# A change to a kernel

A Trainium2 kernel in raw Bass. Each change is traced through the code before it is run; then its result is given, and at the end why.

## The inputs

From the reference program:

~~~python
D_MODEL = 2048
BATCH = 1
SEQ = 128
DEPTH = 1
DEC_BATCH = 1
DEC_SEQ = 256
PAST_LEN = 128
GRID_W = 64
HEAD_DIM = 128
D_MIX = D_MODEL
D_ATTN = D_MIX // 2
D_CONV = D_MIX - D_ATTN
N_HEADS = D_ATTN // HEAD_DIM
N_KV_HEADS = 2
GQA_GROUP = N_HEADS // N_KV_HEADS
D_KV = N_KV_HEADS * HEAD_DIM
CONV_WIDTH = 3
N_EXPERTS = 16
EC_CAPACITY_FACTOR = 2
D_FF_EXPERT = D_MODEL // 2
Q_BLOCK = 128
ROPE_THETA = 10000.0
RMS_EPS = 1e-6
D_IN_PROJ = D_ATTN + 2 * D_KV + 3 * D_CONV
N_MOD = 6
kernel_name = "hybrid_attn_shortconv_ec_moe_dit_step"
_drawn_inputs = setup_inputs
def setup_inputs(seed: int = 0) -> dict:
    key = jax.random.key(seed)
    ks = jax.random.split(key, 24)
    f32 = jnp.float32
    nrm = lambda k, shape, s: jax.random.normal(k, shape, f32) * s
    d_in_s = D_MODEL ** -0.5
    return {
        "x_prompt": nrm(ks[0], (BATCH, SEQ, D_MODEL), 1.0),
        "x_sample": nrm(ks[1], (DEC_BATCH, DEC_SEQ, D_MODEL), 1.0),
        "cache_k": nrm(ks[2], (DEC_BATCH, DEPTH, PAST_LEN, N_KV_HEADS, HEAD_DIM), 1.0),
        "cache_v": nrm(ks[3], (DEC_BATCH, DEPTH, PAST_LEN, N_KV_HEADS, HEAD_DIM), 1.0),
        "c": nrm(ks[4], (DEC_BATCH, D_MODEL), 1.0),
        "c_ctx": nrm(ks[5], (D_MODEL,), 1.0),
        "w_ada": nrm(ks[6], (DEPTH, D_MODEL, N_MOD * D_MODEL), 0.5 * d_in_s),
        "b_ada": nrm(ks[7], (DEPTH, N_MOD * D_MODEL), 0.02),
        "g_norm1": 1.0 + nrm(ks[8], (DEPTH, D_MODEL), 0.02),
        "w_in": nrm(ks[9], (DEPTH, D_MODEL, D_IN_PROJ), d_in_s),
        "g_q": 1.0 + nrm(ks[10], (DEPTH, HEAD_DIM), 0.02),
        "g_k": 1.0 + nrm(ks[11], (DEPTH, HEAD_DIM), 0.02),
        "conv_w": nrm(ks[12], (DEPTH, CONV_WIDTH, D_CONV), CONV_WIDTH ** -0.5),
        "g_attn_out": 1.0 + nrm(ks[13], (DEPTH, D_ATTN), 0.02),
        "g_conv_out": 1.0 + nrm(ks[14], (DEPTH, D_CONV), 0.02),
        "w_out": nrm(ks[15], (DEPTH, D_MIX, D_MODEL), D_MIX ** -0.5),
        "g_norm2": 1.0 + nrm(ks[16], (DEPTH, D_MODEL), 0.02),
        "w_router": nrm(ks[17], (DEPTH, D_MODEL, N_EXPERTS), d_in_s),
        "w_gate": nrm(ks[18], (DEPTH, N_EXPERTS, D_MODEL, D_FF_EXPERT), d_in_s),
        "w_up": nrm(ks[19], (DEPTH, N_EXPERTS, D_MODEL, D_FF_EXPERT), d_in_s),
        "w_down": nrm(ks[20], (DEPTH, N_EXPERTS, D_FF_EXPERT, D_MODEL), D_FF_EXPERT ** -0.5),
    }
def setup_inputs(seed=0):
    import zlib
    import numpy as np
    out = dict(_drawn_inputs(seed))
    spreads = {}
    factors = {'g_norm1': 2.997, 'g_q': 8.0, 'g_attn_out': 8.0, 'g_conv_out': 8.0, 'g_norm2': 8.0}
    for name, (base, spread) in spreads.items():
        noise = np.random.default_rng([zlib.crc32(name.encode()), seed]).standard_normal(out[name].shape)
        drawn = base * np.exp(spread * noise) if base else spread * noise
        out[name] = __import__('jax').numpy.asarray(drawn.astype(out[name].dtype))
    for name, factor in factors.items():
        out[name] = (out[name] * factor).astype(out[name].dtype)
    return out
~~~

## The kernel

This version passes the check below. Parts that the changes do not touch are left out, as marked.

~~~python
from contextlib import ExitStack
import numpy as np
import concourse.bass as bass
from concourse import mybir
F32 = mybir.dt.float32
F32R = mybir.dt.float32r
ALU = mybir.AluOpType
ACT = mybir.ActivationFunctionType
AX_X = mybir.AxisListType.X
P = 128
D = 2048
KC = D // P
T_CTX, T_LAT = 128, 256
T = T_CTX + T_LAT
NT = T // P
HD = 128
# ... lines 17 to 22 left out
D_KV = NKV * HD
N_MOD = 6
NE = 16
FF = D // 2
FC = FF // P
CAP_CTX, CAP_LAT = 2 * T_CTX // NE, 2 * T_LAT // NE
CAP = CAP_CTX + CAP_LAT
PAIRS = NE // 2
ES = 64
# ... lines 32 to 36 left out
SLOT = 4096
BLK = 512
UC = 256
# ... lines 40 to 42 left out
BANK = 512
COLS = [(0, T_CTX), (T_CTX, T)]
EVENTS = 4 * (KC + 1)
EVENTS_FRONT = EVENTS - 4
C_ID, C_ROPE, C_IOTA = 0, P, P + 256
C_OFF = C_IOTA + ES
# ... lines 49 to 51 left out
MATS = [("g", 0), ("u", 0), ("g", 1), ("d", 0), ("u", 1), ("d", 1)]
PER_PAIR = 2 * len(MATS)
RING = 8
# ... lines 55 to 61 stand in the diff
def build(nc, x_prompt, x_sample, cache_k, cache_v, c, c_ctx, w_ada, b_ada, g_norm1, w_in, g_q, g_k, conv_w,
          g_attn_out, g_conv_out, w_out, g_norm2, w_router, w_gate, w_up, w_down, consts,
          y_prompt, y_sample, state_k, state_v):
    with ExitStack() as ctx:
        def sb(name, shape):
            return ctx.enter_context(nc.sbuf_tensor(name, shape, F32))
        def sem(name):
            return ctx.enter_context(nc.semaphore(name))
# ... lines 70 to 72 left out
        ring = sb("ring", [P, RING, SLOT])
# ... lines 74 to 98 left out
        y_rows = x_rows
# ... lines 100 to 102 left out
        at = [0]
# ... lines 104 to 120 left out
        at[0] = cu_at = KC * T - 3 * T
# ... lines 122 to 130 left out
        mod_rows = [late[:, 4 * T:4 * T + BANK], kv_flat[:, 0:BANK]]
        ada_buf = [ring[:, 7, 0:D], ring[:, 7, D:2 * D]]
        sq2, ssum2 = sq, ssum[0]
        ident = sb("ident", [P, P])
        iota_off = sb("iota", [P, ES + 1])
        iota, rank_off = iota_off[:, 0:ES], iota_off[:, ES:ES + 1]
        early = sb("early", [P, 32 * KC + KC * NE + P + 256])
        cond = early[:, 0:32 * KC].rearrange("p (k n) -> p k n", k=KC)
# ... lines 139 to 146 stand in the diff
        shift_sum = mod_rows[0][:, KC * NE:KC * NE + NT * NE].rearrange("p (t e) -> p t e", t=NT)
        vecT = sb("vecT", [P, V_ALL])
        biasT = sb("biasT", [P, N_MOD * KC])
# ... lines 150 to 155 left out
        def moe_piece(n):
            moe_at[0] += n
            assert moe_at[0] <= KC * T
            return hid[:, moe_at[0] - n:moe_at[0]]
        xs = moe_piece(KC * PW).rearrange("p (k s) -> p k s", k=KC)
# ... lines 161 to 167 stand in the diff
        lg_parts = rt[:, 0:T]
        RT = 64
# ... lines 170 to 176 left out
        psum = ctx.enter_context(nc.psum_tensor("psum", [P, 8, BANK], F32))
        bank = [psum[:, i, :] for i in range(8)]
# ... lines 179 to 184 left out
        h_hi, h_parts_ready = sem("h_hi"), sem("h_parts_ready")
        normed, mix_hi, mix_pool = sem("normed"), sem("mix_hi"), sem("mix_pool")
# ... lines 187 to 193 stand in the diff
        sq_ready, sq_added, sums_done = sem("sq_ready"), sem("sq_added"), sem("sums_done")
        var_ready, std_ready, inv_ready = sem("var_ready"), sem("std_ready"), sem("inv_ready")
        gains_ready, mod_rows_out, mod_turned, mod_read = sem("gains_ready"), sem("mod_rows_out"), sem("mod_turned"), sem("mod_read")
# ... lines 197 to 209 left out
        logits_done, logits_out, logits_turned, shifted, exp2_done, aff_ready = sem("logits_done"), sem("logits_out"), sem("logits_turned"), sem("shifted"), sem("exp2_done"), sem("aff_ready")
        aff_turned, rank_ready, rank_turned, routed = sem("aff_turned"), sem("rank_ready"), sem("rank_turned"), sem("routed")
        rows_turned, rows_out = sem("rows_turned"), sem("rows_out")
        pick_ready, gathered, xs_ready, xs_scaled = sem("pick_ready"), sem("gathered"), sem("xs_ready"), sem("xs_scaled")
        give_ready, give_turned, giveT_ready = sem("give_ready"), sem("give_turned"), sem("giveT_ready")
        sil_ready, act_ready, act_turned, actT_ready = sem("sil_ready"), sem("act_ready"), sem("act_turned"), sem("actT_ready")
        y_out, y_last, sent, added = sem("y_out"), sem("y_last"), sem("sent"), sem("added")
        last_turned, last_out = sem("last_turned"), sem("last_out")
        dve_chain = sem("dve_chain")
        state_out, y_stored = sem("state_out"), sem("y_stored")
# ... lines 220 to 224 left out
        down_rows = w_down.rearrange("a e f d -> (a e f) d")
# ... lines 226 to 228 left out
        U_QKV = 2 * o_b // UC
        U_CONV = 2 * 3 * D_CONV // UC
        U_OUT = 2 * D // UC
# ... lines 232 to 239 stand in the diff
            def link(self, ins):
                self.n += 1
                ins.then_inc(self.s, 1)
                self.eng.wait_ge(self.s, self.n)
        block = ctx.enter_context(nc.Block())
        @block.sync
        def _(sp):
            for n in range(NT):
                src = x_prompt[0] if n == 0 else x_sample[0, (n - 1) * P:n * P, :]
                sp.dma_start(x_rows[:, n, :], src).then_inc(x_in[n], 16)
            sp.wait_ge(small_in, 16 * 11)
            for n in range(4):
                sp.dma_start(ring[:, n, :], ada_rows[n * P:(n + 1) * P, 0:SLOT]).then_inc(w_landed[n], 16)
            with sp.Fori(1, N_ADA1 // 4) as i:
                for n in range(4):
                    sp.wait_ge(w_used, 4 * i + (n - 3))
                    sp.dma_start(ring[:, n, :], ada_rows[bass.ds(i * 4 * P + n * P, P), 0:SLOT]).then_inc(w_landed[n], 16)
            def unit_load(u, src, half, col, more=0):
                if u >= RAW:
                    sp.wait_ge(lo_ready, more + (u - RAW + 1))
                elif u == RAW - 1:
                    sp.wait_ge(w_used, N_ADA1 - 2)
                elif u == 0:
                    sp.wait_ge(w_used, N_ADA1 - 3)
                sp.dma_start(raw_unit(u).rearrange("p (k n) -> p k n", n=UC), src[:, 8 * half:8 * half + 8, bass.ds(col, UC)])\
                    .then_inc(raw_landed[u % RAW], 16)
            def perm_move(m):
                sp.wait_ge(mod_rows_out, m + 1)
# ... lines 268 to 273 left out
            def conv_loads(i):
                for j in range(6):
                    unit_load(U_QKV + j, in_rows, j % 2, i * UC + (o_u, o_c, o_b)[j // 2], 6 * i)
            with sp.Fori(0, 2) as i:
                conv_loads(i)
            perm_move(3)
            with sp.Fori(2, D_CONV // UC) as i:
                conv_loads(i)
# ... lines 282 to 289 stand in the diff
                else:
                    src = (gate_rows if what == "g" else up_rows)[bass.ds(pair * 2 * D + e * D + part * 1024, 1024), :]\
                        .rearrange("(p k) n -> p k n", k=8)
                rows = src.shape[1]
# ... lines 294 to 306 stand in the diff
                    sp.wait_ge(ada_free, 2 + 64)
                if slot == 0:
                    sp.wait_ge(lo_ready, U_ALL)
                if slot == 1:
                    sp.wait_ge(unit_used, U_ALL - 1)
                if slot == 2:
                    sp.wait_ge(unit_used, U_ALL)
                if slot == 3:
                    sp.wait_ge(sums_done, 4)
                expert_load(0, WIDE_AT.index(slot // 2 * 2), slot % 2)
            for j in range(HALF_FIRST):
                sp.wait_ge(half_used, j + 1)
                expert_load(0, j + WIDE, 0)
                sp.wait_ge(moe_used, j + 1)
                expert_load(0, j + WIDE, 1)
            for j in range(HALF_FIRST, PER_PAIR):
                sp.wait_ge(moe_used, j + 1)
                expert_load((j + WIDE) // PER_PAIR, (j + WIDE) % PER_PAIR)
            with sp.Fori(1, PAIRS - 1) as i:
# ... lines 326 to 351 stand in the diff
            nc.gpsimd.memset(cond, 0.0).then_inc(ada_free, 1)
            pool.wait_ge(w_used, N_ADA1 - 2)
# ... lines 354 to 368 left out
        def _(pe):
            def mm(out, lhsT, rhs, start, stop):
                return nc.tensor.matmul(out, lhsT, rhs, start=start, stop=stop, skip_group_check=True)
            pe.wait_ge(small_in, 16 * 11)
            nc.tensor.transpose(bank[1][:, 0:V_ALL], vec_rows, ident[0:V_ALL, 0:V_ALL])
            nc.tensor.transpose(bank[2][:, 0:N_MOD * KC], bias_rows, ident[0:N_MOD * KC, 0:N_MOD * KC]).then_inc(vec_turned, 1)
            def turn_groups(groups, src, banks, done, free):
                for g in groups:
                    free(g)
                    for j in range(4):
                        last = nc.tensor.transpose(banks[g % len(banks)][:, j * P:(j + 1) * P], src(g, j), ident[:, :])
                    last.then_inc(done, 1)
# ... lines 381 to 396 left out
            for k in range(N_ADA1):
# ... lines 398 to 401 left out
                if k == 4:
                    pe.wait_ge(ada_free, 2)
                    pe.wait_ge(sq_added, KC)
                    mm(bank[3][:, 0:T], ones, ssum1, True, True).then_inc(sums_done, 1)
# ... lines 406 to 408 left out
            def event(n):
                m, k = 2 + n // (KC + 1), n % (KC + 1)
                if k < KC:
                    t = KC * (m - 2) + k
                    if k == 0 and m > 2:
                        pe.wait_ge(mod_read, m)
                    pe.wait_ge(ada_landed[t % 2], 16 * (t // 2 + 1))
                    ada(bank[0], k, ada_buf[t % 2], k == 0).then_inc(ada_free, 1)
                else:
                    pe.wait_ge(mod_rows_out, m + 1)
                    turn_mod(bank[0], mod_rows[0])
# ... lines 420 to 423 left out
            for u in range(U_QKV):
                b, half = u // 2, u % 2
# ... lines 426 to 503 left out
            for s in range(U_CONV):
# ... lines 505 to 527 left out
                if s == 21:
                    pe.wait_ge(osq_added, 2 * NH)
                    mm(bank[3][:, 0:T], ones, ssum[0], True, True).then_inc(sums_done, 1)
# ... lines 531 to 537 left out
            for n in range(4):
                b, half = OUT_UNITS[n]
                u = U_QKV + U_CONV + n
                pe.wait_ge(lo_ready, u + 1)
                for j in range(2):
                    if n == 0:
                        pe.wait_ge(conv_out, 23 + j)
                    last = half_chunk(u, j, half, mixed, mix_wait if b == 0 and j == 0 else None, FIRST_BANKS[2 * b + j])
# ... lines 546 to 549 left out
                    if n == 0 and j == 0:
                        pe.wait_ge(csq_added, CCH)
                        mm(bank[4][:, 0:T], ones, ssum[1], True, True).then_inc(sums_done, 1)
# ... lines 553 to 563 left out
            def router(chunks):
                for k in chunks:
                    j = 32 * (k % 4)
                    pe.wait_ge(x1_ready, k + 1)
                    for n, (lo, hi) in enumerate(COLS):
                        last = mm(bank[5 + n][j:j + NE, lo:hi], wr_gain3[n][:, k, :], xT[:, k, lo:hi], k < 4, k >= KC - 4)
                return last
            for b in range(2, U_OUT // 2):
                out_half(b, 0)
                if b == 6:
                    pe.wait_ge(router_ready, 1)
# ... lines 575 to 610 stand in the diff
            last.then_inc(rank_turned, 1)
            def gather_quarter(q):
                for kk in range(4):
                    k = 4 * q + kk
                    for t in range(NT):
                        last = mm(bank[4 + q][:, kk * PW:(kk + 1) * PW], h2_rows[:, t, k * P:(k + 1) * P],
                                  pick[:, t * PW:(t + 1) * PW], t == 0, t == NT - 1)
                last.then_inc(gathered, 1)
            def gather(i):
# ... lines 620 to 627 stand in the diff
                    k = 8 * part + kk
                    for half in range(2):
                        off = kk % 4 * FF + half * BLK
                        last = mm(bank[0 if what == "g" else 1][ES * half:ES * half + ES, :],
                                  xs[:, k, e * ES:(e + 1) * ES], ring[:, slot + sub, off:off + BLK], k == 0, k == KC - 1)
                return last
            def down(slot, e, part):
                for j in range(4):
                    rows = actT[:, j * P + part * ES:j * P + (part + 1) * ES]
                    for c in range(4):
                        row = ES * (c % 2 ^ e)
                        off = j % 2 * D + c * BLK
# ... lines 640 to 652 stand in the diff
                for j in range(4):
                    last = nc.tensor.transpose(bank[4][:, j * P:(j + 1) * P], act[:, j * P:(j + 1) * P], ident[:, :])
                last.then_inc(act_turned, 1)
                pe.wait_ge(giveT_ready, 2 * i + 2)
                pe.wait_ge(actT_ready, 2 * i + (e + 1))
# ... lines 658 to 665 stand in the diff
                        if e == 0 and not first:
                            pe.wait_ge(xs_ready, 4 * i + 4)
                        if not start:
                            pe.wait_ge(sil_ready, 2 * i + e)
# ... lines 670 to 676 stand in the diff
                            pe.wait_ge(added, 16 * i)
# ... lines 678 to 694 stand in the diff
                    else:
                        for sub in range(2):
                            if first and q < 2:
# ... lines 698 to 703 stand in the diff
                            last = up_or_gate(slot, what, e, part, sub)
                            if first and q < HALF_FIRST and sub == 0:
                                last.then_inc(half_used, 1)
                    last.then_inc(moe_used, 1)
                    if q == 3:
                        if not first:
                            pe.wait_ge(y_out, 2 * i)
                        else:
                            pe.wait_ge(mod_read, N_MOD)
                        if not first:
                            for k in range(KC):
                                if k >= 4:
                                    pe.wait_ge(added, 16 * i + (k - 19))
                                send_chunk(k, 4 + k % 4)
                        pe.wait_ge(give_ready, i + 1)
                        for n in range(2):
# ... lines 720 to 737 stand in the diff
            pe.wait_ge(pick_ready, 1)
            round_of(0, first=True)
# ... lines 740 to 746 stand in the diff
            def copy(out, in_):
                return nc.scalar.activation(out, in_, ACT.Copy)
            a.dma_start(ident[:, :], consts[:, C_ID:C_ID + P]).then_inc(small_in, 16)
            a.dma_start(rope, consts[:, C_ROPE:C_ROPE + 256]).then_inc(small_in, 16)
            a.dma_start(iota_off[:, :], consts[:, C_IOTA:C_IOTA + ES + 1]).then_inc(small_in, 16)
            for src, row, n in ((c, V_C, 16), (c_ctx.rearrange("(a d) -> a d", a=1), V_CTX, 16), (g_norm1, V_G1, 16),
                                (g_norm2, V_G2, 16), (g_attn_out, V_GA, AC), (g_conv_out, V_GC, CCH)):
                a.dma_start(vec_rows[row:row + n, :], src[0].rearrange("(k p) -> k p", p=P)).then_inc(small_in, 16)
# ... lines 755 to 777 left out
            def hi_part(u):
# ... lines 779 to 781 left out
                copy(w_part(u, 0), raw_unit(u)).then_inc(hi_ready, 1)
# ... lines 783 to 785 left out
            for k in range(1, KC, 2):
# ... lines 787 to 791 left out
                copy(hp[:, 0, k - 1, :], xhatT[:, k - 1, :]).then_inc(h_hi, 1)
                a.wait_ge(h_act, k // 2 + 1)
                copy(hp[:, 0, k, :], xhatT[:, k, :]).then_inc(h_hi, 1)
# ... lines 795 to 805 left out
            for u in range(U_QKV):
# ... lines 807 to 810 left out
                if u % 2:
                    b = u // 2
                    for t in range(NT):
# ... lines 814 to 817 left out
                        dst = kv_rows[:, t, (b - 4) * UC:(b - 3) * UC] if b >= 4 else q_rows[:, t, b * UC:(b + 1) * UC]
# ... lines 819 to 824 left out
            for s in range(U_CONV + 1):
# ... lines 826 to 873 left out
                if s == 22:
                    root(ssum[0])
                    a.wait_ge(state_out, 32)
                    for k in range(AC):
                        a.wait_ge(normed, k + 1)
                        copy(ap[:, 0, k, :], mixT[:, k, :]).then_inc(mix_hi, 1)
# ... lines 880 to 882 left out
            for k in range(CCH):
# ... lines 884 to 887 left out
                copy(cp[:, 0, k, :], mixT[:, AC + k, :]).then_inc(mix_hi, 1)
                if k == 1:
                    hi_part(U_QKV + U_CONV + 2)
            def sq2_chunk(c):
# ... lines 892 to 894 left out
                nc.scalar.activation(sq2[c % 2], xT[:, c, :], ACT.Square).then_inc(sq2_ready, 1)
# ... lines 896 to 900 left out
            a.wait_ge(logits_done, 1)
            copy(lg_parts[:, 0:T_CTX], bank[5][:, 0:T_CTX]).then_inc(logits_out, 1)
            root(rstd2)
            rows_banks = [bank[7], bank[1], bank[2], bank[5]]
            def rows_copy_out(groups):
                for g in groups:
                    a.wait_ge(rows_turned, g + 1)
                    part, half = g // NT // 2, g // NT % 2
                    nc.scalar.activation(h2_rows[:, g % NT, part * 1024:(part + 1) * 1024].rearrange("p (a b) -> p a b", a=8)[:, :, 64 * half:64 * half + 64],
                                         rows_banks[g % 4][:, :].rearrange("p (b a) -> p a b", a=8), ACT.Copy,
# ... lines 911 to 915 left out
            rows_copy_out(range(1, 12))
            def silu(i, e, first):
                a.wait_ge(moe_used, PER_PAIR * i + (2 + 4 * e))
                if not (first and e == 0):
# ... lines 920 to 927 stand in the diff
                last.then_inc(y_out, 1)
            def round_of(i, first=False, last_pair=False):
                silu(i, 0, first)
                for e in range(2):
# ... lines 932 to 957 stand in the diff
            tt, ts, stt = nc.vector.tensor_tensor, nc.vector.tensor_scalar, nc.vector.scalar_tensor_tensor
            copy = nc.vector.tensor_copy
            v.wait_ge(vec_turned, 1)
            copy(vecT[:, :], bank[1][:, 0:V_ALL])
            copy(biasT[:, :], bank[2][:, 0:N_MOD * KC]).then_inc(vec_ready, 1)
# ... lines 963 to 967 left out
            for k in range(KC):
                v.wait_ge(sq_ready, k + 1)
                if k == 0:
                    copy(ssum1, sq1[0]).then_inc(sq_added, 1)
                else:
                    v.wait_ge(sq_added, k)
                    tt(ssum1, ssum1, sq1[k % 2], ALU.add).then_inc(sq_added, 1)
            roots = [0]
            def invert_root(out, sums, n, done=None):
                roots[0] += 1
                ts(out, sums, 1.0 / n, EPS, ALU.mult, ALU.add).then_inc(var_ready, 1)
# ... lines 979 to 984 left out
            v.wait_ge(sums_done, 1)
# ... lines 986 to 993 left out
            def mod_out(m):
                v.wait_ge(mod_turned, m + 1)
                src = bank[(2, 3, 0, 0, 0, 2)[m]][:, :].rearrange("p (c j n) -> p j c n", c=4, j=4)
# ... lines 997 to 1001 left out
            def gains(which, scale_m, row):
                stt(gain[:, which, :, :], mod3[:, scale_m * KC:(scale_m + 1) * KC, :], 1.0,
                    vecT[:, row:row + KC].unsqueeze(2).to_broadcast([P, KC, 2]), ALU.add, ALU.mult).then_inc(gains_ready, 1)
                v.wait_ge(gains_ready, which + 1)
            v.wait_ge(w_used, N_ADA1)
            for m in range(2):
                copy(mod_rows[m], bank[m][:, :]).then_inc(mod_rows_out, 1)
# ... lines 1009 to 1025 left out
            def prep(b):
                src, g0 = (q_rows[:, :, b * UC:(b + 1) * UC], 0) if b < 4 else (kv_rows[:, :, 0:D_KV], HD)
                rows = src.rearrange("p t (h d) -> p t h d", d=HD)
# ... lines 1029 to 1032 left out
                squares = tmp[:, 0:NT * UC].rearrange("p (t h d) -> p t h d", t=NT, d=HD)
                sums = stat[:, 0:2 * NT]
# ... lines 1035 to 1082 left out
            def conv_chunk(b, j):
                src = bank[1 + j][:, 0:T]
# ... lines 1085 to 1169 left out
            def x1_chunk(c):
# ... lines 1171 to 1174 left out
                src = bank[FIRST_BANKS[c] if c < 4 else 1 + c % 2]
# ... lines 1176 to 1184 left out
            def router():
                gains(1, 4, V_G2)
                v.wait_ge(wr_in, 16)
                v.wait_ge(perm_moved, 16 * 16)
                v.wait_ge(vecs_in, 32)
                for m in range(2):
                    last = tt(perm_raw[:, m, :, :], perm_raw[:, m, :, :], perm_vec[:, m, :].unsqueeze(1).to_broadcast([P, 2, KC]), ALU.add)
                ch.link(last)
                stt(perm_raw[:, 1, :, :], perm_raw[:, 1, :, :], 1.0, perm_vec[:, 2, :].unsqueeze(1).to_broadcast([P, 2, KC]),
                    ALU.add, ALU.mult).then_inc(perm_ready, 1)
                for n in range(2):
                    tt(wr_gain3[n], wr, gain[:, 1, :, n:n + 1].to_broadcast([P, KC, NE]), ALU.mult)
                for n in range(2):
                    ch.link(tt(shift_prod.rearrange("p (k e) -> p k e", k=KC), wr,
                               mod3[:, 3 * KC:4 * KC, n:n + 1].to_broadcast([P, KC, NE]), ALU.mult))
                    ch.link(nc.vector.tensor_reduce(shift_sum[:, n, :], shift_prod.rearrange("p (k e) -> p e k", k=KC), AX_X, ALU.add))
                copy(shift_sum[:, 2, :], shift_sum[:, 1, :]).then_inc(router_ready, 1)
# ... lines 1202 to 1217 left out
            v.wait_ge(sums_done, 4)
            invert_root(rstd2, bank[4][:, 64:64 + NT], D, inv_ready)
            v.wait_ge(logits_turned, 1)
# ... lines 1221 to 1248 left out
            stt(rank, rank, rank_off[0:RT], mask, ALU.add, ALU.mult).then_inc(rank_ready, 1)
            v.wait_ge(rank_turned, 1)
            from_tiles(slotP, bank[4][:, P:P + 2 * RT].rearrange("p (h e) -> p h e", h=2)).then_inc(routed, 1)
            def make(i):
                six = [P, 6, ES]
                pick3 = pick.rearrange("p (a s) -> p a s", a=6)
                tt(pick3, slotP[:, bass.ds(6 * i, 6)].unsqueeze(2).to_broadcast(six),
                   iota.unsqueeze(1).to_broadcast(six), ALU.is_equal).then_inc(pick_ready, 1)
                v.wait_ge(pick_ready, i + 1)
                aff = affP[:, bass.ds(6 * i, 6)].rearrange("p (t e) -> p t e", e=2)
                by_tile = pick.rearrange("p (t e s) -> p t e s", t=NT, e=2)
                tt(give[:, :, 0:2 * ES].rearrange("p t (e s) -> p t e s", e=2), by_tile,
                   aff.unsqueeze(3).to_broadcast([P, NT, 2, ES]), ALU.mult)
                last = tt(give[:, :, 2 * ES:], by_tile[:, :, 0, :], aff[:, :, 0:1].to_broadcast([P, NT, ES]), ALU.mult)
                last.then_inc(give_ready, 1)
            def xs_out(i, quarters):
                v.wait_ge(perm_ready, 1)
                for q in quarters:
                    v.wait_ge(gathered, 4 * i + (q + 1))
                    src = bank[4 + q][:, :].rearrange("p (k e s) -> p k e s", k=4, e=2)
                    dst = xs[:, 4 * q:4 * q + 4, :].rearrange("p k (e s) -> p k e s", e=2)
                    for n, (lo, hi) in enumerate(((0, CAP_CTX), (CAP_CTX, ES))):
                        scale = perm_raw[:, 1, n, 4 * q:4 * q + 4].unsqueeze(2).unsqueeze(3).to_broadcast([P, 4, 2, hi - lo])
                        tt(dst[:, :, :, lo:hi], src[:, :, :, lo:hi], scale, ALU.mult).then_inc(xs_scaled, 1)
                    for n, (lo, hi) in enumerate(((0, CAP_CTX), (CAP_CTX, ES))):
                        shift = perm_raw[:, 0, n, 4 * q:4 * q + 4].unsqueeze(2).unsqueeze(3).to_broadcast([P, 4, 2, hi - lo])
                        v.wait_ge(xs_scaled, 8 * i + (2 * q + n + 1))
                        last = tt(dst[:, :, :, lo:hi], dst[:, :, :, lo:hi], shift, ALU.add)
                    last.then_inc(xs_ready, 1)
            def add(k, b):
                for n, (lo, hi) in enumerate(COLS):
                    last = stt(xT[:, k, lo:hi], bank[b][:, lo:hi], mod3[:, 5 * KC + k, n:n + 1], xT[:, k, lo:hi],
                               ALU.mult, ALU.add)
                last.then_inc(added, 1)
# ... lines 1283 to 1289 stand in the diff
                        if not first:
                            for k in range(KC):
                                v.wait_ge(sent, 16 * i + (k - 15))
                                add(k, 4 + k % 4)
                        if not last_pair:
                            v.wait_ge(give_turned, 2 * i + 2)
                            make(i + 1)
# ... lines 1297 to 1320 stand in the diff
    half = HD // 2
    inv = (np.float32(10000.0) ** (-np.arange(0, half, 2, dtype=np.float32) / np.float32(half))).astype(np.float32)
# ... lines 1323 to 1325 left out
    for n in range(T_LAT // P):
        rows = ang[n * P:(n + 1) * P]
# ... lines 1328 to 1350 left out
~~~

## The check

Each version is built for the chip and then run in the instruction-level simulator with its race detector on. The run must end, and the outputs must be finite and agree with the reference within bounds. A version can fail by a data race, a semaphore race, a deadlock, NaN or inf, wrong values, a read of memory that it has not written, or a refusal by the build. The simulator fills memory that was never written with NaN and refuses most reads of bytes that still belong to an earlier tile. The race detector takes semaphore waits and drains, with what follows from them, as order. Queue order serves between TensorE's matmuls and transposes, except in the row-tile case below; on another engine it does not order a compute instruction's write after an earlier compute instruction's read, whatever the distance. It also counts as data races, when nothing orders them, two engines on one PSUM bank and 32-partition quadrant, reads included; two matmuls from different row tiles of one tiling mode into one bank and quadrant; and two Pool instructions in which different Q7 cores both read or both write the same 16 partitions, the cores being counted from each operand's start partition. A wait on an engine's compute instruction covers its earlier compute instructions. Most reads of SBUF or PSUM bytes last written under another tensor's name are refused, padding included.

## Change 1, to the kernel above

~~~diff
--- before.py
+++ after.py
@@ -55,7 +55,10 @@
 WIDE = RING // 2
 LAST = PER_PAIR * (PAIRS - 1)
 FIRST_BANKS = [1, 2, 5, 6]
-LAST_BANKS = [2, 3, 0, 1]
+LAST_MATS = [("g", 0), ("u", 0), ("g", 1), ("u", 1)]
+TAIL = [(0, 512), (512, 512), (1024, 512), (1536, 256), (1792, 256)]
+TAIL_LOADS = [(0, 1024), (1024, 512), (1536, 256), (1792, 256)]
+TAIL_BANKS = [2, 3, 0, 1, 2]
 WIDE_AT = [4, 0, 2, 6]
 FIRST_LOADS = [4, 5, 6, 0, 1, 2, 3, 7]
 HALF_FIRST = WIDE
@@ -139,8 +142,9 @@
         wr = early[:, 32 * KC:32 * KC + KC * NE].rearrange("p (k e) -> p k e", k=KC)
         ones = early[:, 32 * KC + KC * NE:32 * KC + KC * NE + P]
         rope = early[:, 32 * KC + KC * NE + P:]
-        give = early[:, 0:9 * ES].rearrange("p (t s) -> p t s", t=NT)
-        pick = early[:, 9 * ES:15 * ES]
+        pick = early[:, 0:6 * ES]
+        actT1 = early[:, 0:BANK]
+        give = early[:, BANK:BANK + 9 * ES].rearrange("p (t s) -> p t s", t=NT)
         wr_gain = [rope, ssum[1][:, 0:KC * NE]]
         wr_gain3 = [w.rearrange("p (k e) -> p k e", k=KC) for w in wr_gain]
         shift_prod = mod_rows[0][:, 0:KC * NE]
@@ -161,7 +165,8 @@
         act = moe_piece(BANK)
         actT = moe_piece(BANK)
         rt_at = moe_at[0]
-        y_sb = [moe_piece(2 * BANK), moe_piece(2 * BANK)]
+        y_all = moe_piece(4 * BANK)
+        y_sb = [y_all[:, 0:2 * BANK], y_all[:, 2 * BANK:]]
         giveT = [moe_piece(T), moe_piece(T)]
         slotP, affP = moe_piece(6 * PAIRS), moe_piece(6 * PAIRS)
         rt = hid[:, rt_at:rt_at + 4 * BANK]
@@ -187,7 +192,7 @@
         ada_landed = [sem("ada_landed0"), sem("ada_landed1")]
         ada_free = sem("ada_free")
         moe_landed = [sem(f"moe_landed{n}") for n in range(WIDE)]
-        last_landed = [sem(f"last_landed{n}") for n in range(4)]
+        tail_landed = [sem(f"tail_landed{n}") for n in range(len(TAIL_LOADS))]
         moe_used, half_used = sem("moe_used"), sem("half_used")
         vec_turned, vec_ready, cond_ready = sem("vec_turned"), sem("vec_ready"), sem("cond_ready")
         x_turned, x_out_dve, x_out_act = sem("x_turned"), sem("x_out_dve"), sem("x_out_act")
@@ -232,8 +237,15 @@
         U_ALL = U_QKV + U_CONV + U_OUT
         OUT_UNITS = [(0, 0), (1, 0), (0, 1), (1, 1)] + [(b, half) for b in range(2, U_OUT // 2) for half in range(2)]
         DRAINED = [[], [], [0], [1, 2], [3]] + [[s - 1] for s in range(5, U_OUT + 1)]
-        def chunks_of(q):
-            return range(4 * q, 4 * q + 4)
+        def chunks_of(b):
+            first, width = TAIL[b]
+            return range(first // P, (first + width) // P)
+        def tail_slot(load, e):
+            first, width = TAIL_LOADS[load]
+            slot = WIDE_AT[e] if load == 0 else WIDE_AT[min(load + 1, WIDE - 1)]
+            flat = ring[:, slot:slot + 2, :].rearrange("p s n -> p (s n)")
+            at = (0, e * SLOT, e * SLOT // 2, SLOT + e * SLOT // 2)[load]
+            return flat[:, at:at + FC * width].rearrange("p (f n) -> p f n", f=FC)
         class Chain:
             def __init__(self, eng, s):
                 self.eng, self.s, self.n = eng, s, 0
@@ -282,8 +294,8 @@
             perm_move(4)
             for j, (b, half) in enumerate(OUT_UNITS):
                 unit_load(U_QKV + U_CONV + j, out_rows, half, b * UC)
-            def expert_load(pair, q, sub=None):
-                what, e = MATS[q // 2]
+            def expert_load(pair, q, sub=None, mats=MATS):
+                what, e = mats[q // 2]
                 part, slot = q % 2, WIDE_AT[q % WIDE]
                 if what == "d":
                     src = down_rows[bass.ds(pair * 2 * FF + e * FF + part * BLK, BLK), :].rearrange("(p j) n -> p j n", j=4)
@@ -294,13 +306,13 @@
                 dst = ring[:, slot:slot + 2, :].rearrange("p s n -> p (s n)").rearrange("p (k n) -> p k n", k=rows)
                 lo, hi = (0, rows) if sub is None else (sub * rows // 2, (sub + 1) * rows // 2)
                 sp.dma_start(dst[:, lo:hi, :], src[:, lo:hi, :]).then_inc(moe_landed[q % WIDE], 16)
-            def last_down_load(q, sub):
-                e, part, slot = MATS[q // 2][1], q % 2 * 2 + sub, WIDE_AT[q % WIDE] + sub
+            def tail_load(load, e):
+                col, width = TAIL_LOADS[load]
+                dst = tail_slot(load, e)
                 for half in range(2):
                     first = (PAIRS - 1) * 2 * FF + e * FF + half * BLK
-                    src = down_rows[first:first + BLK, part * BLK:(part + 1) * BLK].rearrange("(p j) n -> p j n", j=4)
-                    dst = ring[:, slot, half * 4 * BLK:(half + 1) * 4 * BLK].rearrange("p (j n) -> p j n", j=4)
-                    sp.dma_start(dst, src).then_inc(last_landed[part], 16)
+                    src = down_rows[first:first + BLK, col:col + width].rearrange("(p j) n -> p j n", j=4)
+                    sp.dma_start(dst[:, 4 * half:4 * half + 4, :], src).then_inc(tail_landed[load], 16)
             sp.wait_ge(unit_used, U_QKV + U_CONV)
             for slot in FIRST_LOADS:
                 if slot == 7:
@@ -326,26 +338,18 @@
                 for j in range(PER_PAIR):
                     sp.wait_ge(moe_used, PER_PAIR * i + (j + 1))
                     expert_load(i + (j + WIDE) // PER_PAIR, (j + WIDE) % PER_PAIR)
-            for j, used in ((0, 1), (1, 2)):
+            for j in range(WIDE):
+                sp.wait_ge(moe_used, LAST + j + 1)
+                expert_load(PAIRS - 1, j + WIDE, mats=LAST_MATS)
+            for load, e, used in ((0, 0, 5), (0, 1, 6), (1, 0, 7), (1, 1, 7), (2, 0, 8), (2, 1, 8), (3, 0, 8), (3, 1, 8)):
                 sp.wait_ge(moe_used, LAST + used)
-                expert_load(PAIRS - 1, j + WIDE)
-            for j, used in ((2, 3), (3, 4)):
-                sp.wait_ge(moe_used, LAST + used)
-                for sub in range(2):
-                    last_down_load(j + WIDE, sub)
-            for j, used in ((4, 5), (5, 6)):
-                sp.wait_ge(moe_used, LAST + used)
-                expert_load(PAIRS - 1, j + WIDE)
-            for j, used in ((6, 7), (7, 9)):
-                for sub in range(2):
-                    sp.wait_ge(moe_used, LAST + used + sub)
-                    last_down_load(j + WIDE, sub)
-            for q in range(4):
-                cols = slice(q * BLK, (q + 1) * BLK)
-                sp.wait_ge(last_out, NT * (q + 1))
+                tail_load(load, e)
+            for b, (col, width) in enumerate(TAIL):
+                cols = slice(col, col + width)
+                sp.wait_ge(last_out, NT * (b + 1))
                 sp.dma_start(y_prompt[0, :, cols], y_rows[:, 0, cols]).then_inc(y_stored, 16)
                 sp.dma_start(y_sample[0, :, cols].rearrange("(n p) d -> p n d", p=P), y_rows[:, 1:NT, cols]).then_inc(y_stored, 16)
-            sp.wait_ge(y_stored, 16 * 8)
+            sp.wait_ge(y_stored, 16 * 2 * len(TAIL))
         @block.gpsimd
         def _(pool):
             nc.gpsimd.memset(ones, 1.0).then_inc(ada_free, 1)
@@ -575,36 +579,37 @@
                     mm(bank[4][:, 0:NT * NE], ones, shift_sum.rearrange("p t e -> p (t e)"), True, True)
                     router(range(0, 10))
                 if b == 7:
-                    router(range(10, 13))
+                    router(range(10, 14))
                 out_half(b, 1)
             event(EVENTS_FRONT)
-            router(range(13, KC)).then_inc(logits_done, 1)
+            router(range(14, KC)).then_inc(logits_done, 1)
+            def sums(squares, n):
+                for t in range(NT):
+                    last = mm(bank[4][:, 64 + t:65 + t], squares[:, t * P:(t + 1) * P], ones[:, 0:1], n == 0 and t == 0, n == 2)
+                return last
             pe.wait_ge(sq2_added, KC - 2)
+            sums(ssum2, 0)
+            pe.wait_ge(logits_out, 2)
+            for t in range(NT):
+                last = nc.tensor.transpose(bank[3][:, t * P:(t + 1) * P], lg_parts[:, t * P:(t + 1) * P], ident[:, :])
+            last.then_inc(logits_turned, 1)
             pe.wait_ge(sq2_ready, KC)
-            for t in range(NT):
-                for n, squares in enumerate((ssum2, sq2[0], sq2[1])):
-                    last = mm(bank[4][:, 64 + t:65 + t], squares[:, t * P:(t + 1) * P], ones[:, 0:1], n == 0, n == 2)
-            last.then_inc(sums_done, 1)
+            sums(sq2[0], 1)
+            sums(sq2[1], 2).then_inc(sums_done, 1)
             rows_banks = [bank[7], bank[1], bank[2], bank[5]]
             def rows_free(g):
                 if g >= 4:
                     pe.wait_ge(rows_out, g - 3)
             def rows_src(g, j):
                 return xT[:, g // NT * 4 + j, g % NT * P:(g % NT + 1) * P]
-            turn_groups(range(3), rows_src, rows_banks, rows_turned, rows_free)
-            pe.wait_ge(logits_out, 2)
-            for t in range(NT):
-                last = nc.tensor.transpose(bank[3][:, t * P:(t + 1) * P], lg_parts[:, t * P:(t + 1) * P], ident[:, :])
-            last.then_inc(logits_turned, 1)
-            turn_groups(range(3, 5), rows_src, rows_banks, rows_turned, rows_free)
-            event(EVENTS_FRONT + 1)
+            turn_groups(range(4), rows_src, rows_banks, rows_turned, rows_free)
             pe.wait_ge(aff_ready, 1)
             for h in range(2):
                 last = nc.tensor.transpose(bank[3][0:RT, h * P:(h + 1) * P], aff2[:, h, :], ident[:, :])
             last.then_inc(aff_turned, 1)
-            turn_groups(range(5, 9), rows_src, rows_banks, rows_turned, rows_free)
-            event(EVENTS_FRONT + 2)
-            turn_groups(range(9, 12), rows_src, rows_banks, rows_turned, rows_free)
+            turn_groups(range(4, 8), rows_src, rows_banks, rows_turned, rows_free)
+            event(EVENTS_FRONT + 1)
+            turn_groups(range(8, 12), rows_src, rows_banks, rows_turned, rows_free)
             pe.wait_ge(rank_ready, 1)
             for h in range(2):
                 last = nc.tensor.transpose(bank[4][:, P + h * RT:P + (h + 1) * RT], rank[:, h * P:(h + 1) * P], ident[0:RT, 0:RT])
@@ -620,8 +625,8 @@
                 pe.wait_ge(pick_ready, i + 1)
                 for q in range(4):
                     gather_quarter(q)
-            def send_chunk(k, b, by_block=False):
-                n, o = (k // 2 % 2, k // 4 * UC + k % 2 * P) if by_block else (k // 4 % 2, k // 8 * BLK + k % 4 * P)
+            def send_chunk(k, b):
+                n, o = k // 4 % 2, k // 8 * BLK + k % 4 * P
                 mm(bank[b][:, 0:T], y_sb[n][:, o:o + P], giveT[n], True, True).then_inc(sent, 1)
             def up_or_gate(slot, what, e, part, sub):
                 for kk in range(4 * sub, 4 * sub + 4):
@@ -640,13 +645,15 @@
                         last = mm(bank[2 + c // 2][row:row + ES, :], rows, ring[:, slot + j // 2, off:off + BLK],
                                   part == 0 and j == 0, part == 1 and j == 3)
                 return last
-            def down_block(slot, e, part, out):
+            def down_tail(b, out):
+                first, width = TAIL[b]
+                load = max(n for n, (at, _) in enumerate(TAIL_LOADS) if at <= first)
+                at = first - TAIL_LOADS[load][0]
                 for f in range(FC):
-                    rows = actT[:, (f % 4) * P + (f // 4) * ES:(f % 4) * P + (f // 4 + 1) * ES]
-                    for half in range(2):
-                        off = (2 * f + half) * UC
-                        row = ES * (half ^ e)
-                        last = mm(out[row:row + ES, :], rows, ring[:, slot, off:off + UC], f == 0, f == FC - 1)
+                    for e, rows in enumerate((actT, actT1)):
+                        o = (f % 4) * P + (f // 4) * ES
+                        last = mm(out[ES * e:ES * e + ES, 0:width], rows[:, o:o + ES], tail_slot(load, e)[:, f, at:at + width],
+                                  f == 0, f == FC - 1)
                 return last
             def turn_act(i, e):
                 pe.wait_ge(act_ready, 2 * i + (e + 1))
@@ -658,8 +665,9 @@
             def landed(i, q, first):
                 pe.wait_ge(moe_landed[q % WIDE], 48 * i + (32 if first and q < WIDE else 16 * (q // WIDE + 3)))
             def round_of(i, first=False, last_pair=False):
-                for q in range(PER_PAIR):
-                    what, e = MATS[q // 2]
+                mats = LAST_MATS if last_pair else MATS
+                for q in range(2 * len(mats)):
+                    what, e = mats[q // 2]
                     part, slot = q % 2, WIDE_AT[q % WIDE]
                     start = first and e == 0
                     if part == 0 and what == "g":
@@ -670,7 +678,7 @@
                     if part == 0 and what == "u" and not start:
                         pe.wait_ge(act_ready, 2 * i + e)
                     if part == 0 and what == "d":
-                        if e == 1 and not last_pair:
+                        if e == 1:
                             gather(i + 1)
                             pe.wait_ge(xs_ready, 4 * i + 5)
                         if not first:
@@ -678,17 +686,6 @@
                         if not start:
                             pe.wait_ge(y_out, 2 * i + e)
                         turn_act(i, e)
-                    if last_pair and what == "d":
-                        for sub in range(2):
-                            block = 2 * part + sub
-                            pe.wait_ge(last_landed[block], 32 * (e + 1))
-                            out = bank[LAST_BANKS[block]][:, 0:UC] if e else bank[2 + block // 2][:, block % 2 * UC:(block % 2 + 1) * UC]
-                            down_block(slot + sub, e, block, out).then_inc(moe_used, 1)
-                            if e == 1:
-                                if block:
-                                    turn_result(block - 1)
-                                send_last(block)
-                        continue
                     landed(i, q, first)
                     if what == "d":
                         last = down(slot, e, part)
@@ -698,6 +695,8 @@
                                 for quarter in ([0, 1], [2], [3], [])[2 * q + sub]:
                                     gather_quarter(quarter)
                                 if q == 0 and sub == 0:
+                                    event(EVENTS_FRONT + 2)
+                                if q == 0 and sub == 1:
                                     pe.wait_ge(mod_rows_out, N_MOD)
                                     turn_mod(bank[2], act)
                                 pe.wait_ge(xs_ready, 2 * q + sub + 1)
@@ -720,18 +719,24 @@
                             for t in range(NT):
                                 last = nc.tensor.transpose(bank[2 + n][:, t * P:(t + 1) * P], give[:, t, n * ES:n * ES + P], ident[:, :])
                             last.then_inc(give_turned, 1)
-            def send_last(q):
-                pe.wait_ge(y_last, q + 1)
-                if q == 0:
-                    pe.wait_ge(y_out, 2 * PAIRS - 1)
-                for k, b in zip(chunks_of(q), [4, 5, 6, 7] if q == 0 else [7, 4, 5, 6]):
-                    if q and b < 7:
-                        pe.wait_ge(last_out, NT * (q - 1) + b - 3)
-                    send_chunk(k, b, by_block=True)
-            def turn_result(q):
-                pe.wait_ge(added, 16 * (PAIRS - 1) + 4 * (q + 1))
+                    if last_pair and q == 5:
+                        pe.wait_ge(added, 16 * i)
+                        turn_act(i, 0)
+                    if last_pair and q == 7:
+                        turn_act(i, 1)
+            def send_last(b):
+                pe.wait_ge(y_last, b + 1)
+                for n, k in enumerate(chunks_of(b)):
+                    to = (4, 5, 6, 7)[n] if b == 0 else (7, 4, 5, 6)[n]
+                    if b and to < 7:
+                        pe.wait_ge(last_out, NT * (b - 1) + to - 3)
+                    mm(bank[to][:, 0:T], y_all[:, k * P:(k + 1) * P], giveT[0], True, True).then_inc(sent, 1)
+            def turn_result(b):
+                pe.wait_ge(added, 16 * (PAIRS - 1) + chunks_of(b)[-1] + 1)
                 for t in range(NT):
-                    for j, k in enumerate(chunks_of(q)):
+                    if b:
+                        pe.wait_ge(last_out, NT * (b - 1) + t + 1)
+                    for j, k in enumerate(chunks_of(b)):
                         last = nc.tensor.transpose(bank[4 + t][:, j * P:(j + 1) * P], xT[:, k, t * P:(t + 1) * P], ident[:, :])
                     last.then_inc(last_turned, 1)
             pe.wait_ge(rows_out, 12)
@@ -740,7 +745,13 @@
             with pe.Fori(1, PAIRS - 1) as i:
                 round_of(i)
             round_of(PAIRS - 1, last_pair=True)
-            turn_result(3)
+            for b in range(len(TAIL)):
+                pe.wait_ge(tail_landed[max(b - 1, 0)], 64)
+                down_tail(b, bank[TAIL_BANKS[b]]).then_inc(moe_used, 1)
+                if b:
+                    turn_result(b - 1)
+                send_last(b)
+            turn_result(len(TAIL) - 1)
         @block.scalar
         def _(act_e):
             a = act_e
@@ -920,8 +931,8 @@
                     a.wait_ge(act_turned, 2 * i + e)
                 nc.scalar.activation(act.rearrange("p (a b) -> p a b", a=4), bank[0][:, :].rearrange("p (b a) -> p a b", a=4),
                                      ACT.Silu).then_inc(sil_ready, 1)
-            def rows_copy(i, e, last_pair=False):
-                a.wait_ge(moe_used, PER_PAIR * i + (10 if last_pair else 8 + 4 * e))
+            def rows_copy(i, e):
+                a.wait_ge(moe_used, PER_PAIR * i + (8 + 4 * e))
                 for half in range(2):
                     row = ES * (half ^ e)
                     last = copy(y_sb[half][row:row + ES, :].rearrange("p (b n) -> p b n", b=2), psum[row:row + ES, 2:4, :])
@@ -932,26 +943,24 @@
                     a.wait_ge(give_turned, 2 * i + (e + 1))
                     copy(giveT[e], bank[2 + e][:, 0:T]).then_inc(giveT_ready, 1)
                 silu(i, 1, first)
-                rows_copy(i, 0, last_pair)
                 if not last_pair:
+                    rows_copy(i, 0)
                     rows_copy(i, 1)
-            def result_out(q):
+            def result_out(b):
+                first, width = TAIL[b]
                 for t in range(NT):
-                    a.wait_ge(last_turned, NT * q + t + 1)
-                    copy(y_rows[:, t, q * BLK:(q + 1) * BLK], bank[4 + t][:, :]).then_inc(last_out, 1)
+                    a.wait_ge(last_turned, NT * b + t + 1)
+                    copy(y_rows[:, t, first:first + width], bank[4 + t][:, 0:width]).then_inc(last_out, 1)
             round_of(0, first=True)
             with a.Fori(1, PAIRS - 1) as i:
                 round_of(i)
             round_of(PAIRS - 1, last_pair=True)
-            for q in range(4):
-                a.wait_ge(moe_used, LAST + 13 + q)
-                for half in range(2):
-                    row = ES * (half ^ 1)
-                    last = copy(y_sb[half][row:row + ES, q * UC:(q + 1) * UC], bank[LAST_BANKS[q]][row:row + ES, 0:UC])
-                last.then_inc(y_last, 1)
-                if q:
-                    result_out(q - 1)
-            result_out(3)
+            for b, (first, width) in enumerate(TAIL):
+                a.wait_ge(moe_used, LAST + 2 * len(LAST_MATS) + b + 1)
+                copy(y_all[:, first:first + width], bank[TAIL_BANKS[b]][:, 0:width]).then_inc(y_last, 1)
+                if b:
+                    result_out(b - 1)
+            result_out(len(TAIL) - 1)
         @block.vector
         def _(v):
             ch = Chain(v, dve_chain)
@@ -1283,7 +1292,7 @@
             def round_of(i, first=False, last_pair=False):
                 for e in range(2):
                     v.wait_ge(sil_ready, 2 * i + (e + 1))
-                    v.wait_ge(moe_used, PER_PAIR * i + (4 if e == 0 else 12 if last_pair else 10))
+                    v.wait_ge(moe_used, PER_PAIR * i + (4 if e == 0 else 8 if last_pair else 10))
                     by_row = act.rearrange("p (a b) -> p a b", a=4)
                     tt(by_row, bank[1][:, :].rearrange("p (b a) -> p a b", a=4), by_row, ALU.mult).then_inc(act_ready, 1)
                     if e == 0:
@@ -1297,24 +1306,25 @@
                     elif not last_pair:
                         xs_out(i + 1, range(3))
                     v.wait_ge(act_turned, 2 * i + (e + 1))
-                    copy(actT, bank[4][:, :]).then_inc(actT_ready, 1)
+                    copy(actT1 if last_pair and e else actT, bank[4][:, :]).then_inc(actT_ready, 1)
                     if e and not last_pair:
                         xs_out(i + 1, range(3, 4))
             v.wait_ge(routed, 1)
             v.wait_ge(rows_out, 12)
+            make(0)
+            xs_out(0, range(2))
             v.wait_ge(ada_free, 2 + 64)
-            make(0)
             copy(act, bank[0][:, :]).then_inc(mod_rows_out, 1)
-            xs_out(0, range(4))
+            xs_out(0, range(2, 4))
             mod_out(N_MOD - 1)
             round_of(0, first=True)
             with v.Fori(1, PAIRS - 1) as i:
                 round_of(i)
             round_of(PAIRS - 1, last_pair=True)
-            for q in range(4):
-                for n, (k, b) in enumerate(zip(chunks_of(q), [4, 5, 6, 7] if q == 0 else [7, 4, 5, 6])):
-                    v.wait_ge(sent, 16 * (PAIRS - 1) + 4 * q + n + 1)
-                    add(k, b)
+            for b in range(len(TAIL)):
+                for n, k in enumerate(chunks_of(b)):
+                    v.wait_ge(sent, 16 * (PAIRS - 1) + k + 1)
+                    add(k, (4, 5, 6, 7)[n] if b == 0 else (7, 4, 5, 6)[n])
 def constants():
     out = np.zeros((P, C_ALL), np.float32)
     out[:, C_ID:C_ID + P] = np.eye(P, dtype=np.float32)
~~~

### Trace

1. Hunks, in the diff's order.
- Constants: `LAST_BANKS` goes; `LAST_MATS`, `TAIL`, `TAIL_LOADS`, `TAIL_BANKS` come.
- `early` carving: `pick` to 0:384, `actT1` 0:512, `give` 512:1088.
- `y_all` replaces the two `y_sb` pieces as one of 4*BANK, with views into it.
- Semaphores: `last_landed` becomes `tail_landed[0..3]`.
- `chunks_of`, `tail_slot`: ring slots for the last pair's down weights.
- SP: `expert_load(mats=)`, `tail_load`, tail waits, stores over `TAIL`.
- PE front: router split 10..14 and 14..16; `sums` in bank 4 cols 64..66; logits transposes earlier; event 65 later; event 66 leaves this place.
- PE `send_chunk`, `down_tail`: banks 2, 3, 0, 1, 2.
- PE `round_of`: `mats`; first round gets `event(EVENTS_FRONT + 2)` at q 0, sub 0, and the `mod_rows_out` wait with `turn_mod` at q 0, sub 1.
- PE last pair: `turn_act` at q 5 and 7, `send_last`, `turn_result`, final loop.
- ACT: `rows_copy`, `result_out`, final loop.
- DVE: threshold 8, `actT1`, order of `make(0)`, `xs_out`, the `ada_free` wait and `copy(act, bank[0])`; final adds.

2. `early` holds 32*16 + 16*16 + 128 + 256 = 1152 columns: cond 0:512, wr 512:768, ones 768:896, rope 896:1152. `give` ends at 512 + 576 = 1088, inside it. Does `pick` land on cond while it is still wanted? `EVENTS_FRONT` = 4*17 - 4 = 64. Event 64 is 64 // 17 = 3, remainder 13, so m = 5, k = 13; events 65 and 66 are k = 14 and 15; event 67 would be the turn. Chunk k of cond is columns 32k to 32k+32, so k = 13..15 lie in 416:512, beyond 384. Chunks 0..11 were read on PE before `last.then_inc(rank_turned, 1)`, and DVE passes `v.wait_ge(rank_turned, 1)` before `make(0)`. The body of `ada` is left out; the name and the index k are what the printed lines give. Closed by that wait.

3. `give` covers wr, ones and part of rope. Their PE readers, `router` and `sums` among them, also precede `rank_turned`; wr is otherwise read by DVE in `router()`, and its links order those reads. Closed by the same wait.

4. `sums`: only n = 0, t = 0 starts in bank 4. By the Trainium skill's PSUM page, a starting matmul clears the bits of the whole bank in the quadrants written, so t = 1 and 2 then overwrite on clear bits and n = 1, 2 add. No other start in bank 4 comes between; the logits transposes go to bank 3. The values hold. The earlier readers of bank 4's shift columns are in lines left out.

5. Router 10..14 at b = 7: chunk 13 comes from b = 6, whose `out_half(6, 1)` was issued before; `x1_ready` 14 can arrive. Chunks 14 and 15 wait until after `out_half(7, 1)`. `k >= KC - 4` still stops the four row groups at k = 12..15. Closes.

6. Now the move of event 66. PE, first round, q = 0: `MATS[0]` is ("g", 0), so `start` is true and the waits under `not first` and `not start` are skipped. Then by hand:
- sub 0: `gather_quarter(0)`, `gather_quarter(1)` into banks 4 and 5.
- sub 0: `event(66)`: m = 5, k = 15, waits `ada_landed`, then `ada(bank[0], k, ...)` adds the last of the m = 5 sums into bank 0 and raises `ada_free` to 2 + 64.
- sub 0: `pe.wait_ge(xs_ready, 1)`.
- sub 0: `up_or_gate(slot, "g", 0, 0, 0)`, k = 0..3, output `bank[0][ES*half:...]`, start at k = 0.
- sub 1: `gather_quarter(2)`, then `pe.wait_ge(mod_rows_out, N_MOD)` and `turn_mod(bank[2], act)`.

7. DVE, same stretch: `make(0)`; `xs_out(0, range(2))`, which raises `xs_ready` to 1 and then 2; `v.wait_ge(ada_free, 2 + 64)`; `copy(act, bank[0][:, :]).then_inc(mod_rows_out, 1)`; `xs_out(0, range(2, 4))`.
Question: does anything hold the gate matmuls of sub 0 behind this copy? The wait PE does hold is `xs_ready` >= 1. That increment belongs to quarter 0's last `tt`, issued before quarter 1's work and before the copy. So it says nothing about the copy. The wait that covers the copy, `mod_rows_out` >= 6, stands under `q == 0 and sub == 1`, after the sub 0 gate matmuls.

8. Might the `up_or_gate` of sub 0 go to another bank? Its line reads `bank[0 if what == "g" else 1]`, with rows 0:64 and 64:128 over 512 columns: all of bank 0, all four quadrants. The copy reads `bank[0][:, :]`. The overlap is complete. The printed hunk runs straight from `pe.wait_ge(xs_ready, 2 * q + sub + 1)` to `last = up_or_gate(...)`, so no left-out line stands between them.
Might weight arrival order it? `landed(0, 0, True)` waits on a DMA only, and SP's loads for the first pair wait on events of the output projection, `sums_done` and the like, not on `mod_rows_out` 6. No.

9. Before the change, the `mod_rows_out` wait stood at sub 0 and all ada events preceded the first round, so the copy came first. Now DVE's read of bank 0 and PE's writes to bank 0 are unordered. The PSUM page calls a TensorE write against a VectorE read in one bank and quadrant a collision, and the check counts it as a race. The data are also at risk: a gate matmul with start overwrites the sixth modulation row before it is saved.

10. Timing only decides the data: after `xs_ready` 1, DVE still has four `tt` of quarter 1 ahead of the copy, while PE can start the gate at once. The unordered pair exists on any schedule.

11. Remaining places. `tail_slot`: load 0 fills slot pairs 4 and 0 with 8*1024 = 8192 words; load 1 pair 2 at 0 and 4096; load 2 pair 6 at 0 and 2048; load 3 pair 6 at 4096 and 6144. All end within 8192. The load waits 5, 6, 7 and 8 match the last readers q = 4..7 of pairs 4, 0, 2 and 6.

12. Each tail load is two e times two halves, 4*16 = 64, the value waited for; block 0 and block 1 share load 0, as `max(b - 1, 0)` says. `TAIL_BANKS[4]` is bank 2 again; block 4 is written after `send_last(3)` waited `y_last` 4, which follows ACT's copy of block 0. Closes.

13. `actT1` overlaps `pick` (0:384). Its write comes in the last pair after `act_turned`, which PE raises after all gathers, so the reads are done. `y_all` is written 128 rows by ACT per block and read under `y_last`; no earlier tensor name changes, since all are views of one tensor.

14. Stores: two per block, five blocks, 16*2*5 matches. No deadlock was found: DVE's `ada_free` wait needs event 66, which PE issues after gathers 0 and 1 without needing DVE beyond `pick_ready`.

15. Weighing: the one fault is bank 0 in the first expert round. PE's sub 0 gate matmuls are released by `xs_ready` 1, while DVE's `copy(act, bank[0][:, :])` comes later and is covered only by the wait at sub 1. It is certain in the ordering and met at the first round, before anything in the tail. A lost modulation row would show as wrong values, but the race detector should meet the pair first. The forecast is a data race.

Verdict before the run: it fails with a data race (chance of passing: 4 in 100).

### Result

The version failed with a data race.

~~~text
PsumBankConflict: PSUM bank conflict (core 0): DVE READ(psum) and the earlier PE WRITE(psum) both use PSUM bank 0, partitions 0-31, and nothing orders them: the earlier instruction is PE instruction #3513 and engine DVE is only synchronized with PE instructions through #3506.
Prior Instruction I-4555 :  PE Matmult out=[dt.float32@psum_set:[[4096, 64], [1, 512]]] in=[dt.float32@ring_set+19456:[[32768, 128], [1, 512]], dt.float32@hid_set+384:[[6144, 128], [1, 64]]] start_tensor_calc=False stop_tensor_calc=False tile_size=(128, 64) tile_position=(0, 0) 
Current Instruction I-7360 : DVE TensorCopy wait:S[ada_free]>=66 out=[dt.float32@hid_set+2048:[[6144, 128], [1, 512]]] in=[dt.float32@psum_set:[[4096, 128], [1, 512]]]  update:S[mod_rows_out]++1
~~~

## Trying a fix

Steps 6 to 9 found this fault. PE I-4555 is an expert 0 gate matmul into bank 0; DVE I-7360, gated by `ada_free` >= 66, reads that bank. PE needs `mod_rows_out` >= `N_MOD` before the sub 0 matmuls. Waiting right after event 66 supplies it and keeps the event's new place.

~~~diff
--- before.py
+++ after.py
@@ -697,6 +697,6 @@
                                 if q == 0 and sub == 0:
                                     event(EVENTS_FRONT + 2)
+                                    pe.wait_ge(mod_rows_out, N_MOD)
                                 if q == 0 and sub == 1:
-                                    pe.wait_ge(mod_rows_out, N_MOD)
                                     turn_mod(bank[2], act)
                                 pe.wait_ge(xs_ready, 2 * q + sub + 1)
~~~

The wait puts the DVE read of bank 0 before every gate matmul. It adds no cycle: DVE needs gathers 0 and 1 and `ada_free` 66, all issued by PE before the wait, and `xs_out` for quarters 2 and 3 comes after the copy. `turn_mod` at sub 1 stays behind the same wait. The main risk is a second fault in the rewritten tail, hidden until now; its counts, banks and slots close on a recount, so a pass is likely. Chance of passing: 85 in 100.

The patched version passed the check.

The pass confirms that this missing order was the only fault the check met. The patched version was not run on a chip. The patch cures the fault. It moves one wait and keeps event 66 and `turn_mod` in their new places. Given up is the overlap of the first gate matmuls of sub 0 with quarter 1 of `xs_out` and with the copy.

## Why change 1 failed

The rule that decides the case: a wait on an engine's compute instruction covers that instruction and its earlier compute instructions, not a later one of the same engine. The check also counts two engines on one PSUM bank and quadrant without order as a data race, reads included.

Before the change the `mod_rows_out` wait stood at sub = 0, ahead of the gate matmuls.

A chip can be harmed: the Trainium skill's PSUM page says a TensorE write and a VectorE read in one bank and quadrant at the same time raise `PSUM_COLLISION`, and the starting matmul can overwrite the row.

The trace in hindsight. The forecast was right, by the right cause; steps 6 to 9 decided it.
Step 9 is right that all ada events preceded the first round before the change: the removed lines show `event(EVENTS_FRONT + 2)` before the `rank` transposes, and event 67 would be the turn, with no `ada` matmul; that work is `turn_mod` in the round.
Step 8 is loose in two places that do not touch the finding: the printed hunk ends at the `xs_ready` wait, and `up_or_gate` is the next printed line of the kernel; and the load of slot 7 waits for `ada_free` at 2 + 64, which event 66 raises.
Step 13's "written 128 rows by ACT per block and read under `y_last`" is true of the tail blocks only: earlier rounds write `y_all` through `y_sb`, 64 rows at a time, by `rows_copy` under `y_out`.
Steps 2 and 4 rested on left-out lines for `ada` and the earlier readers of bank 4. The first result confirms step 9, that the pair is unordered, and the patched version's pass met no fault at the places of steps 2 and 4.

To carry over. When a matmul group that fills a PSUM bank is moved to a later point, check that the wait covering the bank's evacuation still precedes the next writer of that bank, since an earlier increment of the evacuating engine does not cover a later copy.
